# A change to a kernel

A Trainium2 kernel in Tile. Each change is traced through the code before it is run; then its result is given, and at the end why.

## The inputs

From the reference program:

~~~python
D_MODEL = 1024
BATCH = 1
SEQ = 1024
DEPTH = 2
MEM_LEN = 256
EPS = 1e-6
GLA_HEADS = 4
GLA_DV = 96
GLA_DK = 48
GLA_QK = GLA_HEADS * GLA_DK
GLA_WIDTH = GLA_HEADS * GLA_DV
GLA_GATE_RANK = 16
GLA_TAU = 16.0
GLA_CHUNK = 64
CONV_WIDTH = 256
CONV_K = 3
MLA_HEADS = 6
MLA_NOPE = 64
MLA_ROPE = 32
MLA_V = 64
MLA_Q_RANK = 256
MLA_KV_RANK = 256
MLA_WIDTH = MLA_HEADS * MLA_V
ROPE_BASE = 10000.0
Q_BLOCK = 128
D_MIX = GLA_WIDTH + CONV_WIDTH + MLA_WIDTH
MEM_HEADS = 4
MEM_HEAD_DIM = 128
MEM_INNER = MEM_HEADS * MEM_HEAD_DIM
IN_SPLITS = (GLA_QK, GLA_QK, GLA_WIDTH, GLA_GATE_RANK, GLA_WIDTH,
             CONV_WIDTH, CONV_WIDTH, CONV_WIDTH, CONV_WIDTH,
             MLA_Q_RANK, MLA_KV_RANK, MLA_ROPE, MLA_WIDTH)
IN_WIDTH = sum(IN_SPLITS)
kernel_name = 'hybrid_gla_shortconv_mla_memory_trunk'
_drawn_inputs = setup_inputs
def setup_inputs(seed: int = 0) -> dict:
    key = jax.random.key(seed)
    ks = jax.random.split(key, 24)
    f32 = jnp.float32
    def dense(k, fan_in, fan_out):
        return jax.random.normal(k, (DEPTH, fan_in, fan_out), f32) * (fan_in ** -0.5)
    def gain(k, n):
        return 1.0 + 0.02 * jax.random.normal(k, (DEPTH, n), f32)
    x = jax.random.normal(ks[0], (BATCH, SEQ, D_MODEL), f32)
    mem = jax.random.normal(ks[1], (BATCH, MEM_LEN, D_MODEL), f32)
    offset = jax.random.randint(ks[2], (BATCH, 1), 0, 1024, dtype=jnp.int32)
    positions = jnp.arange(SEQ, dtype=jnp.int32)[None, :] + offset
    return {
        'x': x,
        'mem': mem,
        'positions': positions,
        'norm_mix': gain(ks[3], D_MODEL),
        'w_in': dense(ks[4], D_MODEL, IN_WIDTH),
        'gla_w_gate': dense(ks[5], GLA_GATE_RANK, GLA_QK),
        'gla_b_gate': 0.02 * jax.random.normal(ks[6], (DEPTH, GLA_QK), f32),
        'gla_norm': gain(ks[7], GLA_DV),
        'conv_w': jax.random.normal(ks[8], (DEPTH, CONV_K, CONV_WIDTH), f32) * (CONV_K ** -0.5),
        'mla_q_norm': gain(ks[9], MLA_Q_RANK),
        'mla_w_uq': dense(ks[10], MLA_Q_RANK, MLA_HEADS * (MLA_NOPE + MLA_ROPE)),
        'mla_kv_norm': gain(ks[11], MLA_KV_RANK),
        'mla_w_ukv': dense(ks[12], MLA_KV_RANK, MLA_HEADS * (MLA_NOPE + MLA_V)),
        'w_out': dense(ks[13], D_MIX, D_MODEL),
        'norm_xattn': gain(ks[14], D_MODEL),
        'norm_mem': gain(ks[15], D_MODEL),
        'mem_wq': dense(ks[16], D_MODEL, MEM_INNER),
        'mem_wk': dense(ks[17], D_MODEL, MEM_INNER),
        'mem_wv': dense(ks[18], D_MODEL, MEM_INNER),
        'mem_wo': dense(ks[19], MEM_INNER, D_MODEL),
        'norm_final': 1.0 + 0.02 * jax.random.normal(ks[20], (D_MODEL,), f32),
    }
def setup_inputs(seed=0):
    import zlib
    import numpy as np
    out = dict(_drawn_inputs(seed))
    spreads = {}
    factors = {'gla_b_gate': 8.0,
     'gla_norm': 5.538,
     'mla_q_norm': 8.0,
     'mla_kv_norm': 8.0,
     'norm_xattn': 8.0,
     'norm_mem': 8.0,
     'norm_final': 2.95}
    for name, (base, spread) in spreads.items():
        noise = np.random.default_rng([zlib.crc32(name.encode()), seed]).standard_normal(out[name].shape)
        drawn = base * np.exp(spread * noise) if base else spread * noise
        out[name] = __import__('jax').numpy.asarray(drawn.astype(out[name].dtype))
    for name, factor in factors.items():
        out[name] = (out[name] * factor).astype(out[name].dtype)
    return out
~~~

## The kernel

This version passes the check below. Parts that the changes do not touch are left out, as marked.

~~~python
import math
from contextlib import ExitStack, nullcontext
import numpy as np
import concourse.bass as bass
import concourse.tile as tile
from concourse import mybir
from concourse._compat import with_exitstack
F32 = mybir.dt.float32
F32R = mybir.dt.float32r
I32 = mybir.dt.int32
U32 = mybir.dt.uint32
AF = mybir.ActivationFunctionType
ALU = mybir.AluOpType
AX = mybir.AxisListType
P = 128
D = 1024
S = 1024
NT = S // P
KT = D // P
DEPTH = 2
MEM = 256
EPS = 1e-6
DK = 48
DV = 96
CH = 64
TAU = 16.0
HEADS = 6
MHEADS = 4
SCALE = 1.0 / math.sqrt(96)
XSCALE = 1.0 / math.sqrt(128)
NWIN = 25
NEG = -1e30
def weave(*gens):
    live = [[g, n, 0.0] for g, n in gens]
    while live:
        for item in list(live):
            item[2] += item[1]
            while item[2] >= 1.0:
                item[2] -= 1.0
                try:
                    next(item[0])
                except StopIteration:
                    live.remove(item)
                    break
def chain(*gens):
    for g in gens:
        yield from g
def run(g):
    for _ in g:
        pass
BUFS = {"s": 60, "p": 9, "pt": 4, "tq": 1, "gt": 4}
BANKS = {"mm": 1, "S": 4, "t": 2, "v": 1}
PAIR = {
    "q1": ("t", "mm"), "k1": ("v", "S"), "gv": ("S", "v"), "gg": ("S", "v"), "mg": ("mm", "t"),
    "conv0": ("mm", "S"), "conv1": ("S", "t"), "lat0": ("mm", "S"), "lat1": ("v", "t"),
    "op": ("S", "t"), "xo": ("t", "S"), "xq0": ("S", "S"), "xq": ("mm", "S"), "mk": ("mm", "t"),
    "mv": ("mm", "S"), "fin": ("v", "t"),
}
ON_VECTOR = {
    "win": (3,), "acc": (0, 2), "conv": (0, 2), "gla": (1, 3), "q": (0,), "mla": (0, 2),
    "wk": (0, 2), "wv": (0, 2), "wq": (0, 2),
}
class Trunk:
    def __init__(self, ctx, tc, A, depth=DEPTH, dbg=None):
        self.tc = tc
        self.nc = tc.nc
        self.A = A
        self.depth = depth
        self.dbg = dbg or {}
        self.cp = ctx.enter_context(tc.tile_pool(name="cp", bufs=1))
        self.sp = ctx.enter_context(tc.tile_pool(name="sp", bufs=1))
        self.wp = ctx.enter_context(tc.tile_pool(name="wp", bufs=1))
        self.mp = ctx.enter_context(tc.tile_pool(name="mp", bufs=1))
        self.dp = ctx.enter_context(tc.tile_pool(name="dp", bufs=1, space=bass.MemoryType.DRAM))
        self.pp = ctx.enter_context(tc.tile_pool(name="pp", bufs=1, space=bass.MemoryType.PSUM))
    def g(self, name, dtype=F32, tag="s", shape=None):
        return self.sp.tile(shape or [P, 512], dtype, tag=tag, bufs=BUFS[tag], name=name)
    def g2(self, name, dtype=F32, tag="s"):
        return [self.g(f"{name}_{c}", dtype, tag) for c in range(2)]
    def parts(self, name):
        return self.g2(name + "_h", F32R), self.g2(name + "_l", F32R)
    def psum(self, tag, name, shape=None):
        return self.pp.tile(shape or [P, 512], F32, tag=tag, bufs=BANKS[tag], name=name)
    def small(self, name, n=4):
        return self.mp.tile([P, n], F32, tag="small", bufs=16, name=name)
    def wraw(self, ap, shape, name):
        raw = self.wp.tile(shape, F32, tag="wr", bufs=2, name=name + "_r")
        self.nc.sync.dma_start(raw, ap)
        return raw
    def wsplit(self, raw, shape, name, eng=None, pin=False):
        hi = self.wp.tile(shape, F32R, tag="w", bufs=6, name=name + "_h")
        lo = self.wp.tile(shape, F32R, tag="w", bufs=6, name=name + "_l")
        ins = self.nc.scalar.copy(hi, raw)
        if pin:
            self.tc.keep_in_program_order(ins)
        n = shape[1]
        step = max(1, n // 2)
        for a in range(0, n, step):
            b = slice(a, a + step)
            self.sub(eng or self.nc.gpsimd, lo[:, b], raw[:, b], hi[:, b])
        return hi, lo
    def wload(self, ap, shape, name, eng=None):
        return self.wsplit(self.wraw(ap, shape, name), shape, name, eng)
    def wtile(self, ap, name, k=KT, eng=None):
        hi, lo = self.wload(ap.rearrange("p (k c) -> p k c", k=k), [P, k, ap.shape[1] // k], name, eng)
        return lambda kk: (hi[:, kk, :], lo[:, kk, :])
    def pick(self, what, n):
        return self.nc.vector if n % 4 in ON_VECTOR[what] else self.nc.gpsimd
    def sub(self, eng, lo, src, hi):
        return eng.tensor_tensor(lo, src, hi.bitcast(F32), op=ALU.subtract)
    def mul(self, eng, out, a, b):
        eng.tensor_tensor(out, a, b, op=ALU.mult)
    def split(self, hi, lo, src, g=None, eng=None):
        nc = self.nc
        eng = eng or nc.vector
        if g is None:
            nc.scalar.copy(hi, src)
            self.sub(eng, lo, src, hi)
        else:
            nc.scalar.activation(hi, src, AF.Copy, scale=g)
            nc.vector.scalar_tensor_tensor(lo, src, g, hi.bitcast(F32), op0=ALU.mult, op1=ALU.subtract)
    def setup(self):
        self.apart = False
        nc, A, cp = self.nc, self.A, self.cp
        nc.scalar.preload_act_table_set("natural_log_exp_and_others")
        one = self.g("one", tag="pt", shape=[P, P])
        nc.vector.memset(one, 1.0)
        self.ones = cp.tile([P, P], F32R, name="ones")
        nc.vector.tensor_copy(self.ones, one)
        self.eps = cp.tile([P, 1], F32, name="eps")
        nc.vector.memset(self.eps, EPS)
        self.gains = cp.tile([P, A["gains"].shape[1]], F32, name="gains")
        nc.sync.dma_start(self.gains, A["gains"])
        self.ngbias = cp.tile([P, 2 * DEPTH], F32, name="ngbias")
    def setup2(self):
        nc, A, cp = self.nc, self.A, self.cp
        self.ident = cp.tile([P, P], F32, name="ident")
        nc.sync.dma_start(self.ident, A["c_ident"])
        self.tri = cp.tile([P, P], F32, name="tri")
        nc.sync.dma_start(self.tri, A["c_tri"])
        self.gmask = cp.tile([P, P], F32, name="gmask")
        nc.sync.dma_start(self.gmask, A["c_gmask"])
        cm = self.g("cmaskr", tag="pt", shape=[P, 256])
        nc.sync.dma_start(cm, A["c_cmask"])
        self.cmask = cp.tile([P, 256], mybir.dt.bfloat16, name="cmask")
        nc.vector.tensor_copy(self.cmask, cm)
        dup = self.g("dupr", tag="pt", shape=[P, P])
        nc.sync.dma_start(dup, A["c_dup"])
        self.dup = cp.tile([P, P], F32R, name="dup")
        nc.vector.tensor_copy(self.dup, dup)
        for l in range(self.depth):
            o = GOFF[(l, "gbias")]
            nc.vector.tensor_scalar(self.ngbias[:, 2 * l : 2 * l + 2], self.gains[:, o : o + 2], -1.0, None, op0=ALU.mult)
        self.atb = []
        for i in range(2):
            a = cp.tile([P, 2 * P], F32, name=f"atb{i}")
            nc.gpsimd.memset(a, 0.0)
            self.atb.append(a)
        self.atn = 0
    def gain(self, l, what, i=0):
        off = GOFF[(l, what)] + i
        return self.gains[:, off : off + 1]
    def rope_args(self):
        nc, A, cp = self.nc, self.A, self.cp
        self.te = cp.tile([P, S], F32, name="te")
        self.to = cp.tile([P, S], F32, name="to")
        posi = self.g("posi", I32, "p")
        for c in range(2):
            nc.sync.dma_start(
                posi[64 * c : 64 * c + 64], A["positions"][:, c * 512 : c * 512 + 512].broadcast_to([64, 512])
            )
        e = nc.vector
        ang = self.g("ang", tag="p")
        nc.vector.tensor_copy(ang, posi)
        o = GOFF["rope"]
        invf, ca, cb, cc = (self.gains[:, o + i : o + i + 1] for i in range(4))
        e.tensor_scalar(ang, ang, invf, 1.0, op0=ALU.mult, op1=ALU.mult)
        n = self.g("ropen", tag="p")
        magic = 1.5 * 2.0**23
        for inv, pieces in RED:
            e.tensor_scalar(n, ang, inv, magic, op0=ALU.mult, op1=ALU.add)
            e.tensor_scalar(n, n, -magic, 1.0, op0=ALU.add, op1=ALU.mult)
            for c in pieces:
                e.scalar_tensor_tensor(ang, n, -c, ang, op0=ALU.mult, op1=ALU.add)
        nc.scalar.activation(n, ang, AF.Abs)
        e.tensor_scalar(ang, ang, cb, cc, op0=ALU.mult, op1=ALU.add)
        e.scalar_tensor_tensor(ang, n, ca, ang, op0=ALU.mult, op1=ALU.add)
        pi = float(np.float32(math.pi))
        if pi > math.pi:
            pi = float(np.nextafter(np.float32(pi), np.float32(0)))
        e.tensor_scalar(ang, ang, pi, -pi, op0=ALU.min, op1=ALU.max)
        e.memset(self.te[0:64], 1.0)
        e.memset(self.to[64:128], 1.0)
        self.ang = ang
    def rope_tables(self):
        nc = self.nc
        for c in range(2):
            cs = slice(c * 512, c * 512 + 512)
            src = self.ang[64 * c : 64 * c + 64]
            nc.scalar.activation(self.te[64:128, cs], src, AF.Sin)
            nc.scalar.activation(self.to[0:64, cs], src, AF.Sin)
        ins = nc.scalar.preload_act_table_set("natural_log_exp_and_others")
        self.tc.keep_in_program_order(ins)
    def rstd_half(self, acc, out, n, name, scale=None, tag="mm", behind=None):
        nc = self.nc
        hi, lo = self.norm_parts(acc, name)
        with self.tc.issue_after(behind) if behind is not None else nullcontext():
            self.norm_sums(hi, lo, out, n, name, scale, tag)
    def norm_parts(self, acc, name):
        hi, lo = self.g(f"{name}_ah", F32R, "pt"), self.g(f"{name}_al", F32R, "pt")
        self.split(hi, lo, acc)
        return hi, lo
    def norm_sums(self, hi, lo, out, n, name, scale, tag, pin=False):
        nc = self.nc
        ps = self.psum(tag, f"{name}_ms")
        for i, part in enumerate((hi, lo)):
            ins = nc.tensor.matmul(ps, self.ones, part, start=i == 0, stop=i == 1)
            if pin:
                self.pin(ins)
        nc.scalar.activation(out, ps, AF.Ln, scale=1.0 / n, bias=self.eps)
        nc.scalar.activation(out, out, AF.Exp, scale=-0.5)
        if scale is not None:
            nc.vector.tensor_scalar(out, out, scale, None, op0=ALU.mult)
    def begin_stream(self, l, what):
        self.xn = []
        self.acc = None
        self.norm_of = (l, what)
    def absorb(self, m, ht, c, name, src=None, acc_eng=None, tag="pt"):
        nc = self.nc
        l, what = self.norm_of
        if c == 0:
            self.xn.append(([None, None], [None, None]))
            if m == 0:
                self.acc = self.g2(f"{name}_acc", tag="p")
        for i, n in enumerate("hl"):
            self.xn[m][i][c] = self.g(f"{name}_x{m}_{n}{c}", F32R)
        xh, xl = self.xn[m]
        s = ht if src is None else src
        self.split(xh[c], xl[c], s, self.gain(l, what, m))
        if m == 0:
            nc.scalar.activation(self.acc[c], s, AF.Square)
        else:
# ... lines 243 to 246 left out
            )
        nc.sync.dma_start(self.hd[m][c], ht)
    def mm3(self, ps, a, b, first, last, **k):
        nc = self.nc
        nc.tensor.matmul(ps, a[0], b[0], start=first, stop=False, **k)
        nc.tensor.matmul(ps, a[0], b[1], start=False, stop=False, **k)
        self.last_mm = nc.tensor.matmul(ps, a[1], b[0], start=False, stop=last, **k).ins
    def proj(self, ps, w, xs, c):
        n = len(xs)
        for k in range(n):
            xh, xl = xs[k]
            self.mm3(ps, w(k), (xh[c], xl[c]), k == 0, k == n - 1)
    def prelude(self):
        nc, A = self.nc, self.A
        self.hd = [[self.dp.tile([P, 512], F32, name=f"hd{m}_{c}") for c in range(2)] for m in range(KT)]
# ... lines 262 to 264 left out
        def load_x(c, *ms):
            for m in ms:
                self.xr[m, c] = self.g(f"x{m}_{c}")
                nc.sync.dma_start(self.xr[m, c], self.h_in[m][c])
        def load_w(f, *ws):
            for i in ws:
                raws[i, f] = self.g(f"win0_{i}_r{f}", tag="p", shape=[P, 4, P])
                nc.sync.dma_start(
                    raws[i, f], A["w_in"][0, i].rearrange("p (k c) -> p k c", k=KT)[:, 4 * f : 4 * f + 4]
                )
# ... lines 275 to 285 left out
        self.wfirst = [
            [self.wp.tile([P, KT, P], F32R, tag="w", bufs=6, name=f"win0_{i}_{n}") for n in "hl"] for i in range(3)
        ]
        def split_w(f, i):
            hi, lo = (t[:, 4 * f : 4 * f + 4] for t in self.wfirst[i])
            self.pin(nc.scalar.copy(hi, raws[i, f]))
            self.pin(self.sub(nc.vector, lo, raws[i, f], hi))
        self.split_w = split_w
    def pin(self, ins):
        return self.tc.keep_in_program_order(ins)
    def first_products(self):
        nc = self.nc
        self.gq[0], self.gk[0], self.vf[0] = (self.g2(n) for n in ("gq0_0", "gk0_0", "vf0_0"))
        dst = (self.gq[0], self.gk[0], self.vf[0])
        tags = (("S", "S"), ("S", "S"), ("mm", "v"))
        names = ("gq0_0", "gk0_0", "gv0_0")
        pss = [[None, None] for _ in range(3)]
        self.begin_stream(0, "mix")
        self.acc = self.g2("h0_acc", tag="p")
        self.x1 = self.xn = [self.parts(f"h0_x{m}") for m in range(KT)]
        self.R = self.acc
        def parts(m, c):
            hi, lo = (t[c] for t in self.xn[m])
            src, gain = self.xr[m, c], self.gain(0, "mix", m)
            self.pin(nc.scalar.activation(hi, src, AF.Copy, scale=gain))
            self.pin(nc.vector.scalar_tensor_tensor(
                lo, src, gain, hi.bitcast(F32), op0=ALU.mult, op1=ALU.subtract
            ))
        def square(m, c):
            sq = self.acc[c] if m == 0 else self.g(f"h0_sq{m}_{c}")
            self.pin(nc.scalar.activation(sq, self.xr[m, c], AF.Square))
            if m:
                self.pin(nc.vector.tensor_tensor(self.acc[c], self.acc[c], sq, op=ALU.add))
        def product(i, c, *ks):
            for k in ks:
                if k == 0:
                    pss[i][c] = self.psum(tags[i][c], f"{names[i]}_ps{c}")
                a = tuple(t[:, k] for t in self.wfirst[i])
                b = tuple(t[c] for t in self.x1[k])
                for n, (u, v) in enumerate(((0, 0), (0, 1), (1, 0))):
                    self.last_mm = self.pin(nc.tensor.matmul(
                        pss[i][c], a[u], b[v], start=k + n == 0, stop=(k, n) == (KT - 1, 2)
                    )).ins
        def evict(c):
            for i in range(3):
                self.pin(nc.vector.tensor_tensor(dst[i][c], pss[i][c], self.R[c], op=ALU.mult))
        parts(0, 0)
        self.split_w(0, 0)
# ... lines 334 to 363 left out
        for k in range(5):
            square(k, 1)
            product(0, 1, k)
            product(1, 1, k)
        self.norm_sums(nh, nl, self.R[0], D, "n1_0_0", None, "t", pin=True)
        for k in range(5, KT):
            square(k, 1)
# ... lines 371 to 374 left out
        product(2, 1, *range(KT))
        q1 = self.in_q(0, 1, PAIR["q1"])
        self.apart = True
        with self.tc.issue_after(self.last_mm):
            next(q1)
        self.apart = False
        self.norm_sums(nh, nl, self.R[1], D, "n1_0_1", None, "t", pin=True)
        evict(1)
        run(q1)
    def mem_prelude(self):
        nc, A = self.nc, self.A
        self.memd = [self.dp.tile([P, 2, MEM], F32, name=f"memd{g}") for g in range(4)]
        ms = []
        for t in range(2):
            s = self.g2(f"mem{t}")
            r = self.small(f"memr{t}", 2)
            for f in range(2):
                nc.sync.dma_start(s[f], A["mem"][t * P : (t + 1) * P, f * 512 : f * 512 + 512])
                sq = self.g(f"memsq{t}_{f}", tag="pt")
                nc.scalar.activation(sq, s[f], AF.Square, accum_out=r[:, f : f + 1])
            nc.vector.tensor_tensor(r[:, 0:1], r[:, 0:1], r[:, 1:2], op=ALU.add)
            nc.scalar.activation(r[:, 0:1], r[:, 0:1], AF.Ln, scale=1.0 / D, bias=self.eps)
            nc.scalar.activation(r[:, 0:1], r[:, 0:1], AF.Exp, scale=-0.5)
            for f in range(2):
                nc.vector.tensor_scalar(s[f], s[f], r[:, 0:1], None, op0=ALU.mult)
            ms.append(s)
            yield
        for g in range(4):
            ps = self.psum("t", f"memt_{g}")
            for j in range(2):
                k = 2 * g + j
                for t in range(2):
                    nc.tensor.transpose(
                        ps[:, j * MEM + t * P : j * MEM + (t + 1) * P],
                        ms[t][k // 4][:, (k % 4) * P : (k % 4 + 1) * P], self.ident,
                    )
            mt = self.g(f"memT{g}", tag="pt")
            nc.vector.tensor_copy(mt, ps)
            nc.sync.dma_start(self.memd[g].rearrange("p k c -> p (k c)"), mt)
            yield
    def win(self, l, i, name, dst, tags=("mm", "S")):
        w = self.wtile(self.A["w_in"][l, i], f"win{l}_{i}", eng=self.pick("win", i))
        for c in range(2):
            ps = self.psum(tags[c], f"{name}_ps{c}")
            self.proj(ps, w, self.x1, c)
            if self.apart:
                yield
            self.last_evict = self.nc.vector.tensor_tensor(dst(c), ps, self.R[c], op=ALU.mult).ins
            yield
    def silu(self, g, name):
        nc = self.nc
        tmp = self.g(name, tag="gt")
        nc.scalar.activation(tmp, g, AF.Abs)
        nc.scalar.activation(tmp, tmp, AF.Exp, scale=-1.0)
        nc.scalar.activation(tmp, tmp, AF.Ln, bias=1.0)
        nc.vector.scalar_tensor_tensor(tmp, g, 0.0, tmp, op0=ALU.min, op1=ALU.subtract)
        nc.scalar.activation(tmp, tmp, AF.Exp)
        self.mul(nc.gpsimd, g, g, tmp)
    def gate(self, l, i, dram, name):
        gs = []
        def dst(c):
            gs.append(self.g(f"{name}_{c}", tag="gt"))
            return gs[-1]
        n = 0
        for _ in self.win(l, i, name, dst, PAIR[name[:2]]):
            self.silu(gs[n], f"{name}s_{n}")
            self.nc.sync.dma_start(dram[n], gs[n])
            n += 1
            yield
    def in_q(self, l, p, tags=("mm", "S")):
        self.gq[p] = self.g2(f"gq{l}_{p}")
        yield from self.win(l, 5 * p, f"gq{l}_{p}", lambda c: self.gq[p][c], tags)
    def in_k(self, l, p, tags=("mm", "S")):
        self.gk[p] = self.g2(f"gk{l}_{p}")
        yield from self.win(l, 5 * p + 1, f"gk{l}_{p}", lambda c: self.gk[p][c], tags)
    def in_v(self, l, f, tags=("mm", "S")):
        self.vf[f] = self.g2(f"vf{l}_{f}")
        yield from self.win(l, 2 + f, f"gv{l}_{f}", lambda c: self.vf[f][c], tags)
    def v_tokens(self, l):
        nc = self.nc
        for t in range(NT):
            ps = self.psum("t", f"gvt{l}_{t}")
            for f in range(3):
                nc.tensor.transpose(
                    ps[:, f * P : (f + 1) * P], self.vf[f][t // 4][:, (t % 4) * P : (t % 4 + 1) * P], self.ident
                )
            self.gv[t] = self.g(f"gv{l}_{t}", shape=[P, 384])
            nc.scalar.copy(self.gv[t], ps[:, :384])
            if t % 2 == 1:
                yield
    def gla_front(self, l, p):
        nc = self.nc
        bias = self.gain(l, "gbias", p)
        tot = self.mp.tile([P, 2 * NT], F32, tag="tot", bufs=2, name=f"tot{l}_{p}")
        dec = self.mp.tile([P, NT], F32, tag="dec", bufs=2, name=f"dec{l}_{p}")
        self.dec[p] = dec
        q0 = self.gq[p]
        q1 = self.g2(f"gq1_{l}_{p}")
        for c in range(2):
            a = self.g(f"gla_a{l}_{p}_{c}", tag="p")
            b = self.g(f"gla_b{l}_{p}_{c}", tag="p")
            ps = self.psum("t", f"z{l}_{p}_{c}")
            nc.tensor.matmul(ps, self.wg[:, p, :], self.glr[c][0:80], start=True, stop=True)
            nc.scalar.activation(a, ps, AF.Abs, bias=bias)
            nc.scalar.activation(b, ps, AF.Relu, bias=self.ngbias[:, 2 * l + p : 2 * l + p + 1], scale=-1.0)
            nc.scalar.activation(a, a, AF.Exp, scale=-1.0)
            nc.scalar.activation(a, a, AF.Ln, bias=1.0)
            nc.gpsimd.tensor_tensor(b, b, a, op=ALU.add)
            for j in (0, 256):
                js = slice(j, j + 256)
                nc.vector.tensor_tensor_scan(a[:, js], self.cmask, b[:, js], 0.0, op0=ALU.mult, op1=ALU.add)
            tc8 = tot[:, 8 * c : 8 * c + 8]
            nc.vector.tensor_copy(tc8, a.rearrange("p (n c) -> p n c", c=CH)[:, :, CH - 1])
            first = a.rearrange("p (t n c) -> p t n c", n=2, c=CH)[:, :, 0]
            nc.vector.tensor_tensor(
                first, first, tc8.rearrange("p (t n) -> p t n", n=2)[:, :, 0:1].broadcast_to([P, 4, CH]),
                op=ALU.subtract,
            )
            yield
            nc.scalar.activation(b, a, AF.Exp, scale=-1.0 / TAU)
            nc.scalar.activation(a, a, AF.Exp, scale=1.0 / TAU)
            nc.vector.scalar_tensor_tensor(q0[c], q0[c], self.gain(l, "gqs", p), b, op0=ALU.mult, op1=ALU.mult)
            nc.scalar.copy(q1[c][64:128], q0[c][64:128])
            nc.gpsimd.memset(q1[c][0:64], 0.0)
            nc.gpsimd.memset(q0[c][64:128], 0.0)
            self.mul(nc.gpsimd, self.gk[p][c], self.gk[p][c], a)
            yield
        n = NT - 1
        ends = tot[:, 1 : 2 * n + 1].rearrange("p (t n) -> p t n", n=2)[:, :, 0]
        starts = tot[:, 2 : 2 * n + 2].rearrange("p (t n) -> p t n", n=2)[:, :, 0]
        nc.vector.tensor_tensor(dec[:, 0:n], ends, starts, op=ALU.add)
        nc.scalar.activation(dec[:, 0:n], dec[:, 0:n], AF.Exp, scale=-1.0 / TAU)
        self.gq[p] = (q0, q1)
    def gla_start(self, l):
        nc = self.nc
        self.dec = [None, None]
        raw = self.g(f"wgr{l}", tag="pt", shape=[80, 2, P])
        nc.sync.dma_start(raw, self.A["w_gate"][l])
        self.wg = self.g(f"wg{l}", F32R, shape=[80, 2, P])
        nc.scalar.copy(self.wg, raw)
        self.sub(nc.vector, self.wg[64:80], raw[64:80], self.wg[64:80])
        self.glr = self.g2(f"glr{l}", F32R)
        for c in range(2):
            z, q = self.glr[c], self.gq[0][c]
            nc.scalar.copy(z[0:80], q[0:80])
            self.sub(nc.vector, z[32:48], q[0:16], z[0:16])
            nc.scalar.copy(z[64:80], q[0:16])
        self.kr = self.g2(f"kr{l}")
        for c in range(2):
            for dst, (q, r) in enumerate(((0, 64), (1, 0), (1, 0), (0, 64))):
                nc.sync.dma_start(self.kr[c][dst * 16 : dst * 16 + 16], self.gq[q][c][r : r + 16])
    def gla_body(self, l, p):
        nc = self.nc
        q, k, dec = self.gq[p], self.gk[p], self.dec[p]
        Q = None
        st = None
        for t in range(NT):
            c = t // 4
            ts = slice((t % 4) * P, (t % 4 + 1) * P)
            if t % 4 == 0:
                ps = self.psum("t", f"kTps{l}_{p}_{t}")
                for j in range(4):
                    nc.tensor.transpose(ps[:, j * P : (j + 1) * P], k[c][:, j * P : (j + 1) * P], self.ident)
                kT = self.g(f"kT{l}_{p}_{t}", shape=[P, 4, P])
                nc.scalar.copy(kT, ps.rearrange("p (j c) -> p j c", j=4))
            gv = self.gv[t]
            pair = slice(2 * p * DV, 2 * (p + 1) * DV)
            at = self.psum("S", f"at{l}_{p}_{t}")
            for h in range(2):
                nc.tensor.matmul(at[:, h * P : (h + 1) * P], k[c][:, ts], q[h][c][:, ts], start=True, stop=True)
            ab = self.atb[self.atn % 2]
            self.atn += 1
            nc.vector.copy_predicated(
                ab.rearrange("p (h c) -> p h c", h=2),
                self.gmask.bitcast(U32).rearrange("p (o c) -> p o c", o=1).broadcast_to([P, 2, P]),
                at[:, : 2 * P].rearrange("p (h c) -> p h c", h=2),
            )
            if t % 2 == 0:
                osb = self.g(f"osb{l}_{p}_{t}", tag="p", shape=[P, 2, 192])
            o = self.psum("v", f"o{l}_{p}_{t}")
            for h in range(2):
                oc = slice(h * DV, (h + 1) * DV)
                nc.tensor.matmul(
                    o[:, oc], ab[:, h * P : (h + 1) * P], gv[:, (2 * p + h) * DV : (2 * p + h + 1) * DV],
                    start=True, stop=st is None, skip_group_check=True,
                )
                if st is not None:
                    nc.tensor.matmul(
                        o[:, oc], q[h][c][:, ts], st[:, oc], start=False, stop=True, skip_group_check=True,
                    )
            if t < NT - 1:
                u = self.psum("S", f"up{l}_{p}_{t}")
                nc.tensor.matmul(u[:, 0:192], kT[:, t % 4, :], gv[:, pair], start=True, stop=True)
                if Q is None:
                    Q = self.mp.tile([P, 192], F32, tag="Q", bufs=2, name=f"Q{l}_{p}")
                    nc.vector.tensor_copy(Q, u[:, 0:192])
                else:
                    nc.vector.scalar_tensor_tensor(
                        Q, Q, dec[:, t - 1 : t], u[:, 0:192], op0=ALU.mult, op1=ALU.add
                    )
                st = self.mp.tile([P, 192], F32, tag="st", bufs=3, name=f"st{l}_{p}_{t}")
                nc.scalar.activation(st, Q, AF.Copy, scale=dec[:, t : t + 1])
            nc.scalar.copy(osb[:, t % 2, :], o[:, 0:192])
            if t % 2 == 1:
                sq = self.g(f"osq{l}_{p}_{t}", tag="p", shape=[P, 2, 192])
                self.mul(nc.gpsimd, sq, osb, osb)
                ms = self.small(f"oms{l}_{p}_{t}", 4)
                nc.vector.tensor_reduce(ms, sq.rearrange("p t (h d) -> p (t h) d", d=DV), axis=AX.X, op=ALU.add)
                nc.scalar.activation(ms, ms, AF.Ln, scale=1.0 / DV, bias=self.eps)
                nc.scalar.activation(ms, ms, AF.Exp, scale=-0.5)
                for j in range(2):
                    tt = t - 1 + j
                    ov = self.gv[tt][:, 192 * p : 192 * p + 192]
                    nc.vector.tensor_tensor(
                        ov.rearrange("p (h d) -> p h d", d=DV), osb[:, j].rearrange("p (h d) -> p h d", d=DV),
                        ms[:, 2 * j : 2 * j + 2].rearrange("p (a o) -> p a o", o=1).broadcast_to([P, 2, DV]),
                        op=ALU.mult,
                    )
                    nc.sync.dma_start(self.god[tt][:, 192 * p : 192 * p + 192], ov)
                yield
    def gla_mix(self, l):
        nc = self.nc
        for j in range(2):
            hi, lo = self.parts(f"mix{l}_{3 + j}")
            for c in range(2):
                self.split(hi[c], lo[c], self.cy[j][c], eng=self.pick("conv", 2 * j + c))
            self.mix[3 + j] = (hi, lo)
            yield
        for c in range(2):
            go = []
            for j in range(4):
                go.append(self.g(f"go{l}_{c}_{j}", shape=[P, 384]))
                nc.sync.dma_start(go[j], self.god[4 * c + j])
            for f in range(3):
                if c == 0:
                    self.mix[f] = self.parts(f"mix{l}_{f}")
                hi, lo = self.mix[f]
                gt = self.g(f"ggl{l}_{f}_{c}", tag="p")
                nc.sync.dma_start(gt, self.ggd[f][c])
                ps = self.psum("t", f"gmps{l}_{f}_{c}")
                for j in range(4):
                    nc.tensor.transpose(ps[:, j * P : (j + 1) * P], go[j][:, f * P : (f + 1) * P], self.ident)
                nc.vector.scalar_tensor_tensor(gt, ps, self.gain(l, "gnorm", f), gt, op0=ALU.mult, op1=ALU.mult)
                self.split(hi[c], lo[c], gt, eng=self.pick("gla", f + c))
                yield
    def conv(self, l, j):
        nc = self.nc
        base = 10 + 4 * j
        tags = PAIR[f"conv{j}"]
        u = self.g2(f"cc{l}_{j}")
        y = self.g2(f"cy{l}_{j}")
        self.cy[j] = y
        yield from self.win(l, base, f"cc{l}_{j}", lambda c: u[c], tags)
        tmp = {}
        def dst(name):
            def f(c):
                tmp[c] = self.g(f"{name}{l}_{j}_{c}", tag="pt")
                return tmp[c]
            return f
        w = [self.gain(l, "conv", 2 * k + j) for k in range(3)]
        c = 0
        for _ in self.win(l, base + 1, f"ch{l}_{j}", dst("ch"), tags):
            self.mul(nc.gpsimd, u[c], u[c], tmp[c])
            nc.scalar.activation(y[c], u[c], AF.Copy, scale=w[2])
            for s in (1, 2):
                nc.vector.scalar_tensor_tensor(
                    y[c][:, s:], u[c][:, : 512 - s], w[2 - s], y[c][:, s:], op0=ALU.mult, op1=ALU.add
                )
                if c == 1:
                    nc.vector.scalar_tensor_tensor(
                        y[1][:, :s], u[0][:, 512 - s :], w[2 - s], y[1][:, :s], op0=ALU.mult, op1=ALU.add
                    )
            c += 1
            yield
        c = 0
        for _ in self.win(l, base + 3, f"cg{l}_{j}", dst("cg"), tags):
            self.silu(tmp[c], f"cgs{l}_{j}_{c}")
            self.mul(nc.gpsimd, y[c], y[c], tmp[c])
            c += 1
            yield
        c = 0
        for _ in self.win(l, base + 2, f"cb{l}_{j}", dst("cb"), tags):
            self.mul(nc.gpsimd, y[c], y[c], tmp[c])
            c += 1
            yield
    def latent(self, l, what, base):
        nc = self.nc
        raw = [self.g2(f"{what}{l}_{i}") for i in range(2)]
        acc = self.g2(f"{what}acc{l}", tag="pt")
        for i in range(2):
            c = 0
            for _ in self.win(l, base + i, f"{what}{l}_{i}", lambda c: raw[i][c], PAIR[f"lat{i}"]):
                if i == 0:
                    nc.scalar.activation(acc[c], raw[i][c], AF.Square)
                else:
                    sq = self.g(f"{what}sq{l}_{c}", tag="pt")
                    nc.scalar.activation(sq, raw[i][c], AF.Square)
                    nc.vector.tensor_tensor(acc[c], acc[c], sq, op=ALU.add)
# ... lines 673 to 676 left out
        for c in range(2):
            self.rstd_half(acc[c], acc[c], 256, f"{what}{l}_{c}", tag="S")
            for i in range(2):
                hi, lo = parts[i]
                nc.vector.tensor_tensor(raw[i][c], raw[i][c], acc[c], op=ALU.mult)
                self.split(hi[c], lo[c], raw[i][c], self.gain(l, what, i))
        yield
    def krope(self, l):
        nc = self.nc
        for c in range(2):
            kr = self.kr[c]
            cs = slice(c * 512, c * 512 + 512)
            nc.vector.tensor_tensor(kr[0:64], kr[0:64], self.to[0:64, cs], op=ALU.mult)
            ps = self.psum("t", f"yps{l}_{c}")
            parts = self.g(f"krp{l}_{c}", F32R, "pt")
            nc.scalar.copy(parts[0:64], kr[0:64])
            self.sub(nc.vector, parts[64:128], kr[0:64], parts[0:64])
            nc.tensor.matmul(ps, self.dup, parts, start=True, stop=True)
            yh = self.g(f"yh{l}_{c}", F32R, "pt")
            yl = self.g(f"yl{l}_{c}", F32R, "pt")
            nc.scalar.activation(yh, ps, AF.Copy, scale=SCALE)
            nc.vector.scalar_tensor_tensor(yl, ps, SCALE, yh.bitcast(F32), op0=ALU.mult, op1=ALU.subtract)
            for i, t in enumerate((yh, yl)):
                nc.sync.dma_start(self.yd[i][c], t.bitcast(F32))
            yield
    def mla_w(self, l, i):
        hi, lo = self.wload(
            self.A["w_lat"][l, i].rearrange("p (k c) -> p k c", k=2), [P, 2, 384], f"wlat{l}_{i}"
        )
        return lambda k, a, b: (hi[:, k, a:b], lo[:, k, a:b])
    def mla_v(self, l):
# ... lines 708 to 710 left out
        for t in range(NT):
            ts = slice((t % 4) * P, (t % 4 + 1) * P)
            ps = self.psum(("mm", "v", "S")[t % 3], f"Vps{l}_{t}")
            for k in range(2):
                a = tuple(x[t // 4][:, ts] for x in self.ckv[k])
                self.mm3(ps[:, :384], a, wv(k, 0, 384), k == 0, k == 1)
            self.V.append(self.g(f"V{l}_{t}", shape=[P, 384]))
            nc.scalar.copy(self.V[t], ps[:, :384])
            yield
    def mla_k(self, l, p):
        nc = self.nc
        ks = [self.parts(f"k{l}_{2 * p + h}") for h in range(2)]
        for c in range(2):
            ps = self.psum("v" if p else "S", f"kps{l}_{p}_{c}")
            self.proj(ps, lambda k: self.wkn(k, p * P, (p + 1) * P), self.ckv, c)
            for h in range(2):
                hs = slice(64 * h, 64 * h + 64)
                kh, kl = ks[h]
                nc.scalar.activation(kh[c][hs], ps[hs], AF.Copy, scale=SCALE)
                nc.vector.scalar_tensor_tensor(
                    kl[c][hs], ps[hs], SCALE, kh[c][hs].bitcast(F32), op0=ALU.mult, op1=ALU.subtract
                )
                ys = slice(64 - 64 * h, 128 - 64 * h)
                for i in range(2):
                    nc.sync.dma_start(ks[h][i][c][ys].bitcast(F32), self.yd[i][c][ys])
            yield
        self.kp[2 * p], self.kp[2 * p + 1] = ks
    def mla_q(self, l, h):
# ... lines 739 to 746 left out
        for c in range(2):
            cs = slice(c * 512, c * 512 + 512)
            ps = self.psum("v" if c and h in (3, 5) else "S", f"qps{l}_{h}_{c}")
            self.proj(ps, lambda k: w(k, j * P, (j + 1) * P), self.cq, c)
            tq = self.g(f"tq{l}_{h}_{c}", tag="tq")
            nc.vector.tensor_tensor(tq, ps, tab[:, cs], op=ALU.mult)
            self.split(qs[0][c], qs[1][c], tq, eng=self.pick("q", 2 * (h % 2) + c))
            yield
    def mla_rows(self, l, h, ip):
# ... lines 756 to 758 left out
        for i in (2 * ip, 2 * ip + 1):
            width = (i + 1) * P
            qs = slice((i % 4) * P, (i % 4 + 1) * P)
            a = (qp[0][i // 4][:, qs], qp[1][i // 4][:, qs])
            nb = (width + 511) // 512
            nm = self.small(f"nm{l}_{h}_{i}", 2)
            sps = []
            for b in range(nb):
                w = min(512, width - b * 512)
                ps = self.psum("S", f"s{l}_{h}_{i}_{b}")
                self.mm3(ps[:, :w], a, (kp[0][b][:, :w], kp[1][b][:, :w]), True, True)
                if b == nb - 1:
                    nc.vector.tensor_tensor(ps[:, w - P : w], ps[:, w - P : w], self.tri, op=ALU.add)
                nc.vector.tensor_reduce(nm[:, b : b + 1], ps[:, :w], axis=AX.X, op=ALU.max, negate=True)
                sps.append((ps, w))
            sm = self.small(f"sm{l}_{h}_{i}", 2)
            if nb == 2:
                nc.vector.tensor_tensor(nm[:, 0:1], nm[:, 0:1], nm[:, 1:2], op=ALU.min)
            pr = []
            for b, (ps, w) in enumerate(sps):
                x = self.g(f"p{l}_{h}_{i}_{b}", tag="p")
                nc.scalar.activation(x[:, :w], ps[:, :w], AF.Exp, bias=nm[:, 0:1], accum_out=sm[:, b : b + 1])
                pr.append(x)
            if nb == 2:
                nc.vector.tensor_tensor(sm[:, 0:1], sm[:, 0:1], sm[:, 1:2], op=ALU.add)
# ... lines 784 to 791 left out
    def mla_tail(self, l, h, ip):
# ... lines 793 to 831 left out
        if hh == 0:
            self.tq = self.mp.tile([P, 256], F32, tag="avt", bufs=2, name=f"avt{l}_{p}_{ip}")
        tq = self.tq
# ... lines 835 to 844 left out
    def mla_pair_begin(self, l, p):
        nc = self.nc
        self.mgp = self.g2(f"mgl{l}_{p}")
        for c in range(2):
            nc.sync.dma_start(self.mgp[c], self.mgd[p][c])
        self.mix[5 + p] = self.parts(f"mix{l}_{5 + p}")
    def mla_qk(self, l, p):
        yield from self.mla_k(l, p)
        for h in (2 * p, 2 * p + 1):
            yield from self.mla_q(l, h)
# ... lines 855 to 886 left out
    def res_in(self, m, name):
        hr = self.g2(f"{name}{m}", tag="p")
        for c in range(2):
            self.nc.sync.dma_start(hr[c], self.h_in[m][c])
        return hr
    def out_tile(self, m, w, xs, name, tags):
        nc = self.nc
        hr = self.res_in(m, name + "r")
        for c in range(2):
            ps = self.psum(tags[c], f"{name}_ps{m}_{c}")
            self.proj(ps, w, xs, c)
            nc.vector.tensor_tensor(hr[c], ps, hr[c], op=ALU.add)
            self.absorb(m, hr[c], c, name)
            yield
    def out_proj(self, l):
        self.begin_stream(l, "xattn")
        for m in range(KT):
            w = self.wtile(self.A["w_out"][l, m], f"wout{l}_{m}")
            yield from self.out_tile(m, w, self.mix, f"op{l}", PAIR["op"])
# ... lines 906 to 948 left out
        def proj(c):
            pss[c] = self.psum(PAIR["xq" if h else "xq0"][c], f"xqps{l}_{h}_{c}")
            self.proj(pss[c], w, self.x2, c)
# ... lines 952 to 986 left out
        pt = self.psum("t", f"xpt{l}_{h}_{c}_{tp}")
# ... lines 988 to 997 left out
        hs = slice(h * P, (h + 1) * P)
# ... lines 999 to 1010 left out
    def x_heads(self, l, after=iter(())):
# ... lines 1012 to 1024 left out
    def x_out(self, l):
        self.begin_stream(l + 1, "mix")
        for m in range(KT):
            if m % 2 == 0:
                hi, lo = self.wload(
                    self.A["w_mem"][l, 12 + m // 2].rearrange("p (k c) -> p k c", k=8), [P, 8, P], f"wo{l}_{m}"
                )
            w = lambda k: (hi[:, (m % 2) * 4 + k, :], lo[:, (m % 2) * 4 + k, :])
            yield from self.out_tile(m, w, self.ot, f"xo{l}", PAIR["xo"])
# ... lines 1034 to 1038 left out
        hs = []
# ... lines 1040 to 1087 left out
    def dump(self, key):
        if key in self.dbg:
            for m in range(KT):
                for c in range(2):
                    self.nc.sync.dma_start(
                        self.dbg[key][m * P : (m + 1) * P, c * 512 : c * 512 + 512], self.hd[m][c]
                    )
    def dram(self, name, n, shape):
        return [self.dp.tile(shape, F32, name=f"{name}{i}") for i in range(n)]
    def go(self, out):
        tc = self.tc
        self.mgd = [self.dram(f"mgd{i}_", 2, [P, 512]) for i in range(3)]
        self.ggd = [self.dram(f"ggd{i}_", 2, [P, 512]) for i in range(3)]
        self.god = self.dram("god", NT, [P, 384])
        self.yd = [self.dram(f"yd{i}_", 2, [P, 512]) for i in range(2)]
        self.setup()
        self.prelude()
        self.setup2()
        self.layers(out)
# ... lines 1107 to 1186 left out
            def norm2(behind):
                for c in range(2):
                    self.rstd_half(
                        self.acc[c], self.R[c], D, f"n2_{l}_{c}", scale=XSCALE, tag=("t", "v")[c], behind=behind
                    )
# ... lines 1192 to 1203 left out
@with_exitstack
def tile_trunk(ctx: ExitStack, tc: tile.TileContext, A, out, depth=DEPTH, dbg=None):
    Trunk(ctx, tc, A, depth, dbg).go(out)
def _gain_layout():
    off, n = {}, 0
    for l in range(DEPTH):
        for what, k in (
            ("mix", 8), ("xattn", 8), ("mem", 8), ("cq", 2), ("ckv", 2),
            ("conv", 6), ("gbias", 2), ("gqs", 2), ("gnorm", 3),
        ):
            off[(l, what)] = n
            n += k
    off["rope"] = n
    n += 4
    return off, n
GOFF, NGAIN = _gain_layout()
def _reduction():
    def pieces(c, bits, count):
        out = []
        for i in range(count - 1):
            e = math.floor(math.log2(c)) - bits + 1
            p = math.floor(c / 2.0**e) * 2.0**e
            out.append(p)
            c -= p
        out.append(float(np.float32(c)))
        return out
# ... lines 1230 to 1236 left out
RED = _reduction()
# ... lines 1238 to 1265 left out
def _take(w, cols):
    cols = np.asarray(cols)
    out = np.zeros((w.shape[0], len(cols)), w.dtype)
    out[:, cols >= 0] = w[:, cols[cols >= 0]]
    return out
def _ktile(w):
    k, n = w.shape
    return w.reshape(k // P, P, n).transpose(1, 0, 2).reshape(P, -1)
# ... lines 1274 to 1327 left out
        def put(what, cols):
            o = GOFF[(l, what)]
            g[:, o : o + cols.shape[1]] = cols
# ... lines 1331 to 1367 left out
def kernel(**inputs):
# ... lines 1369 to 1372 left out
    for name, v in layout(inputs).items():
        arrays[f"in_{name}"] = v
        A[name] = nc.dram_tensor(f"in_{name}", v.shape, mybir.dt.from_np(v.dtype), kind="ExternalInput").ap()
    out = nc.dram_tensor("out_0", (S, D), F32, kind="ExternalOutput").ap()
# ... lines 1377 to 1381 left out
~~~

## The check

Each version is built for the chip and then run in the instruction-level simulator with its race detector on. The run must end, and the outputs must be finite and agree with the reference within bounds. A version can fail by a data race, a semaphore race, a deadlock, NaN or inf, wrong values, a read of memory that it has not written, or a refusal by the build. The simulator fills memory that was never written with NaN and refuses most reads of bytes that still belong to an earlier tile. Tile gives a tile its slot at its first write; tiles of one tag take their slots in the order in which the code first writes them, while other ready work may be reordered; a deadlock over slots is found when the kernel is built.

## Change 1, to the kernel above

~~~diff
--- before.py
+++ after.py
@@ -48,7 +48,7 @@
 def run(g):
     for _ in g:
         pass
-BUFS = {"s": 60, "p": 9, "pt": 4, "tq": 1, "gt": 4}
+BUFS = {"s": 59, "p": 9, "pt": 4, "tq": 1, "gt": 4}
 BANKS = {"mm": 1, "S": 4, "t": 2, "v": 1}
 PAIR = {
     "q1": ("t", "mm"), "k1": ("v", "S"), "gv": ("S", "v"), "gg": ("S", "v"), "mg": ("mm", "t"),
@@ -157,6 +157,10 @@
             nc.gpsimd.memset(a, 0.0)
             self.atb.append(a)
         self.atn = 0
+        self.stb = [[cp.tile([P, 2 * DV], F32, name=f"stb{p}_{i}") for i in range(2)] for p in range(2)]
+        for pair in self.stb:
+            for a in pair:
+                nc.gpsimd.memset(a, 0.0)
     def gain(self, l, what, i=0):
         off = GOFF[(l, what)] + i
         return self.gains[:, off : off + 1]
@@ -468,8 +472,7 @@
         tot = self.mp.tile([P, 2 * NT], F32, tag="tot", bufs=2, name=f"tot{l}_{p}")
         dec = self.mp.tile([P, NT], F32, tag="dec", bufs=2, name=f"dec{l}_{p}")
         self.dec[p] = dec
-        q0 = self.gq[p]
-        q1 = self.g2(f"gq1_{l}_{p}")
+        q = self.gq[p]
         for c in range(2):
             a = self.g(f"gla_a{l}_{p}_{c}", tag="p")
             b = self.g(f"gla_b{l}_{p}_{c}", tag="p")
@@ -493,10 +496,7 @@
             yield
             nc.scalar.activation(b, a, AF.Exp, scale=-1.0 / TAU)
             nc.scalar.activation(a, a, AF.Exp, scale=1.0 / TAU)
-            nc.vector.scalar_tensor_tensor(q0[c], q0[c], self.gain(l, "gqs", p), b, op0=ALU.mult, op1=ALU.mult)
-            nc.scalar.copy(q1[c][64:128], q0[c][64:128])
-            nc.gpsimd.memset(q1[c][0:64], 0.0)
-            nc.gpsimd.memset(q0[c][64:128], 0.0)
+            nc.vector.scalar_tensor_tensor(q[c], q[c], self.gain(l, "gqs", p), b, op0=ALU.mult, op1=ALU.mult)
             self.mul(nc.gpsimd, self.gk[p][c], self.gk[p][c], a)
             yield
         n = NT - 1
@@ -504,7 +504,6 @@
         starts = tot[:, 2 : 2 * n + 2].rearrange("p (t n) -> p t n", n=2)[:, :, 0]
         nc.vector.tensor_tensor(dec[:, 0:n], ends, starts, op=ALU.add)
         nc.scalar.activation(dec[:, 0:n], dec[:, 0:n], AF.Exp, scale=-1.0 / TAU)
-        self.gq[p] = (q0, q1)
     def gla_start(self, l):
         nc = self.nc
         self.dec = [None, None]
@@ -539,16 +538,15 @@
                 nc.scalar.copy(kT, ps.rearrange("p (j c) -> p j c", j=4))
             gv = self.gv[t]
             pair = slice(2 * p * DV, 2 * (p + 1) * DV)
-            at = self.psum("S", f"at{l}_{p}_{t}")
+            ats = []
             for h in range(2):
-                nc.tensor.matmul(at[:, h * P : (h + 1) * P], k[c][:, ts], q[h][c][:, ts], start=True, stop=True)
+                hs = slice(64 * h, 64 * h + 64)
+                ats.append(self.psum("S", f"at{l}_{p}_{t}_{h}"))
+                nc.tensor.matmul(ats[h][:, 0:P], k[c][hs, ts], q[c][hs, ts], start=True, stop=True)
             ab = self.atb[self.atn % 2]
             self.atn += 1
-            nc.vector.copy_predicated(
-                ab.rearrange("p (h c) -> p h c", h=2),
-                self.gmask.bitcast(U32).rearrange("p (o c) -> p o c", o=1).broadcast_to([P, 2, P]),
-                at[:, : 2 * P].rearrange("p (h c) -> p h c", h=2),
-            )
+            for h in range(2):
+                nc.vector.copy_predicated(ab[:, h * P : (h + 1) * P], self.gmask.bitcast(U32), ats[h][:, 0:P])
             if t % 2 == 0:
                 osb = self.g(f"osb{l}_{p}_{t}", tag="p", shape=[P, 2, 192])
             o = self.psum("v", f"o{l}_{p}_{t}")
@@ -556,12 +554,10 @@
                 oc = slice(h * DV, (h + 1) * DV)
                 nc.tensor.matmul(
                     o[:, oc], ab[:, h * P : (h + 1) * P], gv[:, (2 * p + h) * DV : (2 * p + h + 1) * DV],
-                    start=True, stop=st is None, skip_group_check=True,
+                    start=h == 0, stop=st is None, skip_group_check=True,
                 )
-                if st is not None:
-                    nc.tensor.matmul(
-                        o[:, oc], q[h][c][:, ts], st[:, oc], start=False, stop=True, skip_group_check=True,
-                    )
+            if st is not None:
+                nc.tensor.matmul(o[:, 0:192], q[c][:, ts], st, start=False, stop=True, skip_group_check=True)
             if t < NT - 1:
                 u = self.psum("S", f"up{l}_{p}_{t}")
                 nc.tensor.matmul(u[:, 0:192], kT[:, t % 4, :], gv[:, pair], start=True, stop=True)
@@ -572,8 +568,10 @@
                     nc.vector.scalar_tensor_tensor(
                         Q, Q, dec[:, t - 1 : t], u[:, 0:192], op0=ALU.mult, op1=ALU.add
                     )
-                st = self.mp.tile([P, 192], F32, tag="st", bufs=3, name=f"st{l}_{p}_{t}")
-                nc.scalar.activation(st, Q, AF.Copy, scale=dec[:, t : t + 1])
+                st = self.stb[p][t % 2]
+                for h in range(2):
+                    hs, hd = slice(64 * h, 64 * h + 64), slice(h * DV, (h + 1) * DV)
+                    nc.scalar.activation(st[hs, hd], Q[hs, hd], AF.Copy, scale=dec[hs, t : t + 1])
             nc.scalar.copy(osb[:, t % 2, :], o[:, 0:192])
             if t % 2 == 1:
                 sq = self.g(f"osq{l}_{p}_{t}", tag="p", shape=[P, 2, 192])
~~~

### Trace

1. The diff, hunk by hunk.
 - `BUFS["s"]` goes from 60 to 59 slots of [P, 512] F32, 2048 bytes per partition each.
 - `setup2` adds four persistent tiles `stb{p}_{i}` of [P, 192] F32 in `cp`, zeroed on GpSimd.
 - `gla_front` drops the pair `q1`, its Scalar copy and two memsets. `self.gq[p]` stays a two-element list over c.
 - The `at` product becomes two K=64 matmuls into two PSUM tiles of tag "S".
 - The masked copy becomes two [P, P] instructions.
 - For `o`, only h=0 has `start`, and one K=128 matmul with N=192 adds the state.
 - `st` moves from tag "st" (three slots) to `stb[p][t % 2]`, written in two diagonal blocks.

2. Space. Removed: one s slot, 2048 bytes, and three "st" slots, 3 × 768 = 2304 bytes. Added: 4 × 768 = 3072 bytes. The net is 1280 bytes less per partition, so SBUF cannot overflow through this diff. The PSUM table `BANKS` still sums to 1+4+2+1 = 8.

3. Does 59 slots starve tag "s"? Around the GLA body the old code held `gq1_{l}_{p}`, two tiles per p, until the body's last read. Those are gone, so that demand falls by at least two against a loss of one.
 A phase without `q1` is `out_proj`. `mix` is 8 × 4 = 32 tiles, and `absorb` adds four per m. After m=6 that is 28, making 60 if nothing else is live. With 59, the last m=6 part, `xl[1]`, waits.
 What frees a slot is the m=7, c=0 projection, the last reader of mix's c=0 parts. That projection needs an "S" bank, a weight pair and a `hr` in tag "p". None of these is an s tile first written after the waiting one. Tag "p" holds acc (2), hr6 and hr7 (4), which is 6 of 9. "S" banks are emptied by the add into `hr`, which needs no s slot. The projection can go ahead while `xl[1]` waits, release 16 tiles, and the wait ends.
 How many memory tiles are live alongside is in `mem_kv` and `layers`, which are left out, so the exact peak is not fixed by the printed lines. The printed part shows slack rather than a cycle.

4. Dropping `q1`: are the rows right? Old `q[0]` had rows 64:128 zeroed and old `q[1]` had rows 0:64 zeroed, so head h summed over rows 64h..64h+63 only. New: `k[c][hs, ts]` with `q[c][hs, ts]`, hs = 0:64 or 64:128. The same products remain and only the zero terms vanish. The 16 extra rows that `gla_start` takes from `gq` were already inside the same half before, so their contribution is unchanged.
 Scaling is `q[c], q[c], gain, b` over all 128 rows, as `q0` was. `gla_start` indexes `self.gq[0][c]` as a tile, which fitted the list and not the old tuple of pairs, so it ran before the rebinding; the list now stays a list. In the body `q[c]` is a tile for c=0 and 1, which matches.

5. Legality of the two row tiles. Both operands of each matmul start at partition 0 or at partition 64, matching each other. The Trainium skill's tensor page asks that the tile position match the operands' start partitions, at 0/32/64/96, and 64 fits. Output is 128 partitions from 0.
 Could the two tiles collide? The PSUM page says different row tiles may not write one bank at the same time. `ats.append(self.psum("S", ...))` allocates a separate tile for each h, each [P, 512] F32 = one bank, and two live tiles do not share a bank. No collision arises between them.

6. "S" demand. At t=0: at_0 takes a slot, at_1 a second, both are read by `copy_predicated`, then `up` takes one. At t=3 the same; at t=7 there is no `up`. The body holds at most two in program order, where it held one. Its only yield is at the end of odd t, when all its S tiles have had their readers issued. `mla_rows` holds up to two (`nb` = 2), with no yield between allocation and `Exp` in the printed part. Even if the two met, two plus two is four. First writes of at_0 and at_1 come in allocation order, and at_0's release depends only on its own copy, which needs no later S slot. That closes without a cycle.

7. Masked copies. Output `ab[:, h*P:(h+1)*P]` is [P, 128]; the mask `gmask` viewed as U32 is [P, 128]; data `ats[h][:, 0:P]` is [P, 128]. There is one PSUM input, and the SBUF operands start at partition 0. The broadcast mask was the same for both heads, so the written positions in `atb` stay the same and the zeros from `setup2` persist.

8. The `o` group's bits. At t=0, h=0: `start=True, stop=True` clears the bank's bits and writes 0:96. h=1: `start=False`; columns 96:192 have clear bits, so the matmul overwrites. `st` is None, so the state matmul is absent, and `osb` reads 0:192, all written.
 At t=1: h=0 clears and writes, h=1 overwrites its clear columns, then `o[:, 0:192]` with `start=False` finds all 192 columns set and adds. t=7 is the same.
 Would leaving `start=True` on h=1 have hurt? Yes: it would clear head 0's bits before the state was added. `start=h == 0` avoids that, as the PSUM page's first idiom describes with disjoint columns.
 Could h=1 run before h=0? Both write one tile in one bank, and TensorE pairs there keep queue order; MATMULs complete in program order. The state matmul overlaps both outputs, so it follows both. `skip_group_check=True` is on all three.

9. The state. `st` has rows 0:64 × columns 0:96 and rows 64:128 × columns 96:192, zeros elsewhere. Row r of head 0 multiplies only head 0's columns, so `q^T st` over 128 rows gives each head its own sum. Q's cross-head blocks are still computed but never copied.
 The Scalar instruction reads and writes the same partitions, `dec[hs, t:t+1]` included; `dec` has columns 0..6 written and t < 7.
 Buffers: t=0 writes stb[p][0], read at t=1; t=1 writes stb[p][1], read at t=2; t=2 rewrites [0], waiting for t=1's matmul; t=6 writes [0], read at t=7. Indexing by p keeps the two bodies separate. Layer 1 starts with `st = None` and overwrites only the diagonal blocks, so the zeros survive.
 Who writes the off-diagonal bytes first? `nc.gpsimd.memset(a, 0.0)` in `setup2`, which `go` calls before `layers`.

10. Weighing. The arithmetic is equivalent, and no NaN source appears, since every byte of `stb` and `o[:, 0:192]` is written. The riskiest new access is the start-less h=1 write into `o`, closed by `start=h == 0` on the first matmul in that bank. The remaining doubt is the loss of an s slot in phases whose lines are left out, which would show as a build-time deadlock; printed lines show lower demand in GLA and a waiting part that later work can free. The forecast is a pass.

Verdict before the run: it passes the check (chance of passing: 78 in 100).

### Result

The version passed the check. It also gave the right result on a Trainium2 chip.

## Why change 1 passed

A near version was refused by the build:

~~~text
ValueError: Not enough space for pool "mp" with 4.1875 kb per partition, max_allocated=0 in MemoryType.SB. There was 3.4375 kb per partition left
  Pool allocated at kernel.py:73
  line 1378, in kernel: tile_trunk(tc, A, out)
~~~

From that version to this one:

~~~diff
--- before.py
+++ after.py
@@ -49,5 +49,5 @@
     for _ in g:
         pass
-BUFS = {"s": 60, "p": 9, "pt": 4, "tq": 1, "gt": 4}
+BUFS = {"s": 59, "p": 9, "pt": 4, "tq": 1, "gt": 4}
 BANKS = {"mm": 1, "S": 4, "t": 2, "v": 1}
 PAIR = {
@@ -539,15 +539,13 @@
             gv = self.gv[t]
             pair = slice(2 * p * DV, 2 * (p + 1) * DV)
-            at = self.psum("S", f"at{l}_{p}_{t}")
+            ats = []
             for h in range(2):
                 hs = slice(64 * h, 64 * h + 64)
-                nc.tensor.matmul(at[:, h * P : (h + 1) * P], k[c][hs, ts], q[c][hs, ts], start=True, stop=True)
+                ats.append(self.psum("S", f"at{l}_{p}_{t}_{h}"))
+                nc.tensor.matmul(ats[h][:, 0:P], k[c][hs, ts], q[c][hs, ts], start=True, stop=True)
             ab = self.atb[self.atn % 2]
             self.atn += 1
-            nc.vector.copy_predicated(
-                ab.rearrange("p (h c) -> p h c", h=2),
-                self.gmask.bitcast(U32).rearrange("p (o c) -> p o c", o=1).broadcast_to([P, 2, P]),
-                at[:, : 2 * P].rearrange("p (h c) -> p h c", h=2),
-            )
+            for h in range(2):
+                nc.vector.copy_predicated(ab[:, h * P : (h + 1) * P], self.gmask.bitcast(U32), ats[h][:, 0:P])
             if t % 2 == 0:
                 osb = self.g(f"osb{l}_{p}_{t}", tag="p", shape=[P, 2, 192])
@@ -557,5 +555,5 @@
                 nc.tensor.matmul(
                     o[:, oc], ab[:, h * P : (h + 1) * P], gv[:, (2 * p + h) * DV : (2 * p + h + 1) * DV],
-                    start=True, stop=st is None, skip_group_check=True,
+                    start=h == 0, stop=st is None, skip_group_check=True,
                 )
             if st is not None:
~~~

The tightest place was SBUF space, and `BUFS = {"s": 59, ...}` keeps it right. The near version already has the `stb` tiles and no longer has the "st" tag, but its "s" tag has 60 slots.

The message says "mp" needs 4.1875 KiB per partition with 3.4375 KiB left: a shortage of 0.75 KiB, or 768 bytes. The 4288 bytes it asks for equal the printed `mp` tiles if each `small` slot is padded to 32 bytes: `small` 512, `tot` 128, `dec` 64, `Q` 1536, `avt` 2048.

The four `stb` tiles add 4 × 768 = 3072 bytes to `cp`, while dropping three "st" slots saves only 2304. The difference is the 768 bytes missing, so by this arithmetic the kernel before the change filled its space exactly. Removing `q1` does not help here: "s" reserves its slots by the count in `BUFS`, however many are in use.

Of the lines that differ, only the count of "s" changes SBUF space. One [P, 512] F32 slot is 2048 bytes, which leaves 5.4375 KiB for 4.1875 KiB, or 1.25 KiB spare. The rule, that the pools must fit in a partition, is stated by the message. The near version was refused while being built, so none of its instructions was run.

The trace in hindsight. Step 2 decided it: 2048 + 2304 - 3072 = 1280 bytes saved per partition, which agrees with the near version's shortage of 768 against a slot of 2048. Step 10 nevertheless named the h=1 write into `o` as the riskiest access and left the space sum out of its weighing. Step 3 could not form the full peak of tag "s", because `mem_kv` and `layers` are left out; the passing build settles that 59 slots cause no deadlock. Step 6 rested in part on left-out lines of `mla_rows`; the pass settles its "S" demand as well.

To carry over. When a change moves rotating buffers into persistent per-head-pair tiles in a kernel with almost no free SBUF, total the bytes added and removed per partition, and count a tag's reserved slots rather than the tiles it still uses.
